# A change to a kernel

A Trainium2 kernel in Tile. Each change is traced through the code before it is run; then its result is given, and at the end why.

## The inputs

From the reference program:

~~~python
D_MODEL = 1024
BATCH = 1
SEQ = 1024
DEPTH = 2
N_A = DEPTH // 2
N_B = DEPTH - N_A
EXPAND = 2
A_WIDTH = EXPAND * D_MODEL
POOL_WINDOWS = (2, 4, 8, 16)
N_POOL_GROUPS = len(POOL_WINDOWS)
GROUP_WIDTH = A_WIDTH // N_POOL_GROUPS
HEAD_DIM = 64
N_HEADS = D_MODEL // HEAD_DIM
N_KV_HEADS = max(1, N_HEADS // 8)
GQA_GROUPS = N_HEADS // N_KV_HEADS
B_WIDTH = N_HEADS * HEAD_DIM
WINDOW = 128
BLOCK = 128
N_BUCKETS = 32
MAX_DISTANCE = 128
EPS = 1e-6
NEG_INF = -1e30
kernel_name = "yoco_pool_swa_sink_hybrid"
_drawn_inputs = setup_inputs
def setup_inputs(seed: int = 0) -> dict:
    key = jax.random.key(seed)
    ks = jax.random.split(key, 18)
    D, E, GW = D_MODEL, A_WIDTH, GROUP_WIDTH
    nrm = jax.random.normal
    f32 = jnp.float32
    return {
        "x": nrm(ks[0], (BATCH, SEQ, D), f32),
        "c": nrm(ks[1], (BATCH, D), f32),
        "norm_g": 1.0 + 0.05 * nrm(ks[2], (DEPTH, D), f32),
        "ada_w": 0.5 * D ** -0.5 * nrm(ks[3], (DEPTH, D, 3 * D), f32),
        "ada_b": 0.02 * nrm(ks[4], (DEPTH, 3 * D), f32),
        "a_w_in": D ** -0.5 * nrm(ks[5], (N_A, D, 2 * E), f32),
        "a_w_group": GW ** -0.5 * nrm(ks[6], (N_A, N_POOL_GROUPS, GW, GW), f32),
        "a_scale": 1.0 + 0.1 * nrm(ks[7], (N_A, E), f32),
        "a_w_out": E ** -0.5 * nrm(ks[8], (N_A, E, D), f32),
        "kv_norm_g": 1.0 + 0.05 * nrm(ks[9], (D,), f32),
        "kv_ada_w": 0.5 * D ** -0.5 * nrm(ks[10], (D, 2 * D), f32),
        "kv_ada_b": 0.02 * nrm(ks[11], (2 * D,), f32),
        "w_kv": D ** -0.5 * nrm(ks[12], (D, 2 * N_KV_HEADS * HEAD_DIM), f32),
        "b_w_in": D ** -0.5 * nrm(ks[13], (N_B, D, 2 * B_WIDTH), f32),
        "b_sinks": 0.5 * nrm(ks[14], (N_B, N_HEADS), f32),
        "b_w_out": B_WIDTH ** -0.5 * nrm(ks[15], (N_B, B_WIDTH, D), f32),
        "rel_bias": 0.5 * nrm(ks[16], (N_BUCKETS, N_HEADS), f32),
        "final_g": 1.0 + 0.05 * nrm(ks[17], (D,), f32),
    }
def setup_inputs(seed=0):
    import zlib
    import numpy as np
    out = dict(_drawn_inputs(seed))
    spreads = {}
    factors = {'norm_g': 3.9,
     'ada_b': 3.756,
     'a_scale': 2.896,
     'kv_norm_g': 8.0,
     'kv_ada_b': 8.0,
     'b_sinks': 64.0,
     'rel_bias': 3.267}
    for name, (base, spread) in spreads.items():
        noise = np.random.default_rng([zlib.crc32(name.encode()), seed]).standard_normal(out[name].shape)
        drawn = base * np.exp(spread * noise) if base else spread * noise
        out[name] = __import__('jax').numpy.asarray(drawn.astype(out[name].dtype))
    for name, factor in factors.items():
        out[name] = (out[name] * factor).astype(out[name].dtype)
    return out
~~~

## The kernel

This version passes the check below. Parts that the changes do not touch are left out, as marked.

~~~python
from contextlib import ExitStack
import numpy as np
import concourse.bacc as _bacc
import concourse.bass as bass
import concourse.tile as _tile
from concourse import mybir
from concourse.bass_utils import run_bass_kernel_spmd as _run
from concourse.masks import make_identity
from concourse._compat import with_exitstack
F32 = mybir.dt.float32
F32R = mybir.dt.float32r
AF = mybir.ActivationFunctionType
ALU = mybir.AluOpType
PSUM = bass.MemoryType.PSUM
P = 128
D = 1024
T = 1024
H = 512
KT = D // P
WINDOWS = (2, 4, 8, 16)
EPS = 1e-6
NEG = -1e30
PAD = 16
C_ADAB, C_NG, C_KVB, C_KVG, C_ASC, C_FG, C_SINK = 0, 48, 64, 80, 88, 104, 112
NPACK = 128
LAGS = (6.0, 6.0)
GAPS = (6.9, 6.9, 6.6, 6.6, 6.6, 6.6, 6.6, 6.6)
FIRST = 3.2
PREP = (2.6, 4.0, 2.5)
FINISH = (1.0, 0.5)
AFTER = (0.1, 0.8, 1.4)
STEP = (1.0, 1.75, 2.1)
LATE = 5
ADA = (0, 0, 0, 2, 4, 4, 4, 4, 4, 4, 1, 1, 1, 1, 0, 0)
STAGED = (0, 0, 0, 0, 0, 0, 1, 1, 2, 2, 1, 1, 1, 1, 1, 0)
ENDS = (0, 1, 3, 5, 7)
CONST_FILL = 44
SLOT_FILL = 32
@with_exitstack
def trunk(ctx, tc, xT, c, pack, ada_first, ada_rest, wu0_in, wg0_in, wa, wg, wao, wkv,
          wb, wbo, bias_in, outT):
    nc = tc.nc
    mm = nc.tensor.matmul
    cp = ctx.enter_context(tc.tile_pool(name="const", bufs=1))
    xp = ctx.enter_context(tc.tile_pool(name="xres", bufs=1))
    wp = ctx.enter_context(tc.tile_pool(name="wts", bufs=2))
    hp = ctx.enter_context(tc.tile_pool(name="hpool", bufs=8))
    sp = ctx.enter_context(tc.tile_pool(name="small", bufs=2))
    pp = ctx.enter_context(tc.tile_pool(name="psum", bufs=1, space=PSUM))
    kp = ctx.enter_context(tc.tile_pool(name="kept", bufs=1, space=bass.MemoryType.DRAM))
    BANKS = {"d": 4, "S": 2, "tp": 1, "o": 1}
    def bank(tag):
        return pp.tile([P, H], F32, tag=tag, name="ps_" + tag, bufs=BANKS[tag])
    pair_at = [1]
    def bank_pair():
        i = pair_at[0]
        pair_at[0] += 1
        return bank("d"), bank(("S", "tp", "S", "o")[i % 4])
    def half(q):
        return slice(q * H, (q + 1) * H)
    pk = cp.tile([P, NPACK], F32, name="pk")
    xt, xk = [], []
    def new_x():
        xt[:] = [xp.tile([P, 2, T], F32, tag="x", name="x", bufs=4) for _ in range(KT // 2)]
        xk[:] = [xt[k // 2][:, k % 2, :] for k in range(KT)]
    new_x()
    ident = cp.tile([P, P], F32, name="ident")
    make_identity(nc, ident)
    ones = cp.tile([P, 1], F32, name="ones")
    nc.vector.memset(ones, 1.0)
    invd = cp.tile([P, 1], F32, name="invd")
    nc.vector.memset(invd, 1.0 / D)
    mhalf = cp.tile([P, 8], F32, name="mhalf")
    nc.vector.memset(mhalf, -0.5)
    rcnt = cp.tile([P, 16], F32, name="rcnt")
    for i in range(16):
        nc.gpsimd.memset(rcnt[:, i:i + 1], float(np.float32(1.0) / np.float32(i + 1)))
    asch = cp.tile([P, 16], F32, name="asch")
    nsink = cp.tile([P, 16], F32, name="nsink")
    early = cp.tile([P, 1], F32, name="early")
    nc.scalar.activation(early, ones, AF.Exp)
    adac = cp.tile([P, 64], F32, name="adac")
    acol = cp.tile([P, 28], F32, name="acol")
    cp.tile([P, CONST_FILL], F32, name="fill")
    def split_w(raw):
        wh = wp.tile([P, 1024], F32R, tag="wh", name="wh")
        nc.scalar.copy(out=wh, in_=raw)
        wl = wp.tile([P, 1024], F32R, tag="wl", name="wl")
        nc.vector.tensor_sub(out=wl, in0=raw, in1=wh.bitcast(F32))
        return wh, wl
    def fetch(*srcs):
        r = []
        for src in srcs:
            r.append(wp.tile([P, 1024], F32, tag="raw", name="raw"))
            nc.sync.dma_start(r[-1], src)
        return r
    def load_w(src):
        return split_w(*fetch(src))
    kept_w, turns = {}, [0]
    def keep(key, hi, lo, queue=nc.sync):
        kept_w[key] = [kp.tile([P, 1024], F32, name="kw") for _ in range(2)]
        for dst, src in zip(kept_w[key], (hi, lo)):
            queue.dma_start(dst, src.bitcast(F32))
    def pair_tiles():
        tags = (("raw", "raw"), ("wh", "wl"), ("wh", "wl"))[turns[0] % 3]
        turns[0] += 1
        return [wp.tile([P, 1024], F32R, tag=t, name="w2") for t in tags]
    def rstd_stats(sq, n, more=None):
        st = bank("o")
        for i, t in enumerate((sq,) if more is None else (sq, more)):
            for j in range(n):
                mm(st[:, j:j + 1], t[:, j * P:(j + 1) * P], invd, start=i == 0 and j == 0,
                   stop=j == n - 1 and (i == 1 or more is None))
        v = sp.tile([P, 8], F32, tag="v", name="v")
        nc.vector.tensor_scalar_add(out=v[:, :n], in0=st[:, :n], scalar1=EPS)
        rs = sp.tile([P, 8], F32, tag="rs", name="rs")
        nc.gpsimd.tensor_tensor(out=rs[:, :n], in0=v[:, :n], in1=mhalf[:, :n], op=ALU.pow)
        return rs
    def rstd_spread(rs, n):
        bc = bank("tp")
        for j in range(n):
            mm(bc[:, j * P:(j + 1) * P], rs[:, j:j + 1].broadcast_to([P, P]), ident,
               start=True, stop=True)
        return bc
    def mod_h(xn, a, b, h):
        nc.scalar.activation(h, xn, AF.Identity, bias=b, scale=a)
    def mod_l(xn, a, b, h, l, f_eng=None, l_eng=None):
        if f_eng is nc.scalar:
            nc.scalar.activation(xn, xn, AF.Identity, bias=b, scale=a)
        else:
            nc.vector.tensor_scalar(out=xn, in0=xn, scalar1=a, scalar2=b,
                                    op0=ALU.mult, op1=ALU.add)
        (l_eng or nc.gpsimd).tensor_sub(out=l, in0=xn, in1=h.bitcast(F32))
    def split_mod(xn, a, b, h, l, f_eng=None):
        mod_h(xn, a, b, h)
        mod_l(xn, a, b, h, l, f_eng)
    def xn_tile(k, q, rb, xn=None):
        if xn is None:
            xn = sp.tile([P, H], F32, tag="xn", name="xn", bufs=5)
        nc.vector.tensor_mul(out=xn, in0=xk[k][:, half(q)], in1=rb)
        return xn
    sqh = [None, None]
    sq_t = {}
    def square_s(n, q):
        xs = xk[n][:, half(q)]
        if n == 0:
            sqh[q] = sp.tile([P, H], F32, tag="xn", name="sqh", bufs=5)
            nc.scalar.activation(sqh[q], xs, AF.Square)
        else:
            sq_t[n, q] = sp.tile([P, H], F32, tag="xn", name="sq", bufs=5)
            nc.scalar.activation(sq_t[n, q], xs, AF.Square)
    def square_a(n, q, add=None):
        if n:
            (add or nc.vector).tensor_add(out=sqh[q], in0=sqh[q], in1=sq_t.pop((n, q)))
    def square_add(n, q, add=None):
        square_s(n, q)
        square_a(n, q, add)
    def dense_mm(ps, w, off, acts, k, n):
        lh, ll = w[0][:, off + k * P:off + (k + 1) * P], w[1][:, off + k * P:off + (k + 1) * P]
        mm(ps, lh, acts(k, 0), start=k == 0, stop=False)
        mm(ps, lh, acts(k, 1), start=False, stop=False)
        mm(ps, ll, acts(k, 0), start=False, stop=k == n - 1)
    def passes(ps, w, off, acts, n, start=True, stop=True):
        for k in range(n):
            lh = w[0][:, off + k * P:off + (k + 1) * P]
            ll = w[1][:, off + k * P:off + (k + 1) * P]
            for s, (lhs, hl) in enumerate(((lh, 0), (lh, 1), (ll, 0))):
                for q, p in ps:
                    mm(p, lhs, acts(k, hl, q), start=start and k == 0 and s == 0,
                       stop=stop and k == n - 1 and s == 2)
    with ExitStack() as sa:
        ap = sa.enter_context(tc.tile_pool(name="apool", bufs=1))
        def tmp():
            return ap.tile([P, 2 * PAD + T], F32, tag="tmp", name="tmp", bufs=3)[:, :PAD + T]
        def unit(name, dtype=F32R, shape=(P, 2, 2, H)):
            return ap.tile(list(shape), dtype, tag="h", name=name, bufs=6)
        slots_at = []
        def slot(name):
            if not slots_at:
                slots_at.append(ap.tile([P, SLOT_FILL], F32, name="fill2"))
            return ap.tile([P, 2, H], F32R, tag="wo", name=name, bufs=4)
        dp = sa.enter_context(tc.tile_pool(name="dram", bufs=1, space=bass.MemoryType.DRAM))
        first_t = unit("first", F32, (P, 2, T))
        cact = ap.tile([P, T], F32, name="cact")
        nc.scalar.dma_start(cact[0:1, :], c)
        def ada_dot(raw, ca, col, bcol):
            nc.vector.tensor_tensor_reduce(
                out=raw, in0=raw, in1=ca, scale=0.5, scalar=pk[:, bcol:bcol + 1],
                op0=ALU.mult, op1=ALU.add, accum_out=adac[:, col:col + 1])
        rest_cols = ([(16 + i, C_ADAB + 16 + i) for i in range(8)]
                     + [(48 + i, C_KVB + i) for i in range(16)]
                     + [(24 + i, C_ADAB + 24 + i) for i in range(24)])
        rest_at = [0]
        def ada_step():
            if rest_at[0] < len(rest_cols):
                i = rest_at[0]
                raw = tmp()[:, :T]
                nc.sync.dma_start(raw, ada_rest[i])
                ada_dot(raw, cact, *rest_cols[i])
                rest_at[0] += 1
        def mod_scale(dst, sc, g, n=8):
            nc.vector.scalar_tensor_tensor(
                out=acol[:, dst:dst + n], in0=adac[:, sc:sc + n], scalar=1.0,
                in1=pk[:, g:g + n], op0=ALU.add, op1=ALU.mult)
        wgr = unit("wgr", F32, (P, 4, H))
        wgs = [hp.tile([P, 4, H], F32R, tag="h", name="wgs") for _ in range(2)]
        wus, w0 = [], [unit("w0") for _ in range(4)]
        second_t = ap.tile([P, 2, T], F32, tag="szu", name="second", bufs=1)
# ... lines 209 to 213 left out
        def fetch_c(ci, parts=(slice(0, T),)):
            nc.sync.dma_start(wgr[:, ci, :], wg0_in[ci])
            raws[ci] = wp.tile([P, 1024], F32, tag="raw", name="raw")
            for cols in parts:
                nc.sync.dma_start(raws[ci][:, cols], wu0_in[ci, :, cols])
        def fetch_x(q, ks):
            for k in ks:
                nc.sync.dma_start(xk[k][:, half(q)], xT[k * P:(k + 1) * P, half(q)])
        def fetch_ada(k):
            ads[k] = [wp.tile([P, T], F32, tag=t, name="ad") for t in ("wh", "wl")]
            for i in range(2):
                last = nc.sync.dma_start(ads[k][i], ada_first[k, :, i, :]).ins
            return last
        def split_wg(ci):
            nc.scalar.copy(out=wgs[0][:, ci, :], in_=wgr[:, ci, :])
            nc.gpsimd.tensor_sub(out=wgs[1][:, ci, :], in0=wgr[:, ci, :],
                                 in1=wgs[0][:, ci, :].bitcast(F32))
        def split_wu(ci, cols=slice(0, T)):
            if len(wus) <= ci:
                wus.append(hp.tile([P, 2, T], F32R, tag="h", name="wu"))
            w = wus[ci]
            nc.scalar.copy(out=w[:, 0, cols], in_=raws[ci][:, cols])
            nc.vector.tensor_sub(out=w[:, 1, cols], in0=raws[ci][:, cols],
                                 in1=w[:, 0, cols].bitcast(F32))
        def join_mm(m, ps, ci, passes=(0, 1, 2)):
            for s in passes:
                a, b = ((0, 0), (0, 1), (1, 0))[s]
                mm(ps, wus[ci][:, a, m * P:(m + 1) * P], wgs[b][:, ci, :],
                   start=ci == 0 and s == 0, stop=ci == 3 and s == 2)
        def joined_h(*ms):
            for m in ms:
                nc.scalar.copy(out=w0[m // 2][:, m % 2, 0, :], in_=jb[m])
        def joined_l(*ms):
            for m in ms:
                w = w0[m // 2][:, m % 2]
                nc.vector.tensor_sub(out=w[:, 1, :], in0=jb[m], in1=w[:, 0, :].bitcast(F32))
        def dots(k, i, gain=True):
            ada_dot(ads[k][i], cact, 8 * i + k, C_ADAB + 8 * i + k)
            if i and gain:
                gain_col(k)
        def gain_col(k):
            g = pk[:, C_NG + k:C_NG + k + 1]
            nc.scalar.activation(acol[:, k:k + 1], adac[:, 8 + k:9 + k], AF.Identity,
                                 bias=g, scale=g)
        blk, blk_k = {}, {}
        def block(k, q):
            c, i = k // 4, k % 4
            if (q, c) == (1, 0):
                if (k, q) not in blk_k:
                    t = slot("a21")
                    blk_k[k, q] = t[:, 0, :], t[:, 1, :]
            elif (k, q) not in blk_k:
                if (q, c, i // 2) not in blk:
                    blk[q, c, i // 2] = hp.tile([P, 2, 2, H], F32R, tag="h", name="ha")
                t = blk[q, c, i // 2]
                blk_k[k, q] = t[:, i % 2, 0, :], t[:, i % 2, 1, :]
            return blk_k[k, q]
        def first_parts(k, q):
            return (acol[:, k:k + 1], adac[:, k:k + 1], *block(k, q))
        def first_f(k, q):
            return xk[k][:, half(q)]
        def first_h(k, q):
            a, b, h, _ = first_parts(k, q)
            nc.vector.scalar_tensor_tensor(out=first_f(k, q), in0=first_f(k, q), scalar=a,
                                           in1=rbs[q], op0=ALU.mult, op1=ALU.mult)
            nc.scalar.activation(h, first_f(k, q), AF.Identity, bias=b, scale=1.0)
        def first_l(k, q):
            _, b, h, l = first_parts(k, q)
            nc.vector.scalar_tensor_tensor(out=l, in0=first_f(k, q), scalar=b,
                                           in1=h.bitcast(F32), op0=ALU.add, op1=ALU.subtract)
        psu = {}
        def first_mm(k, q, passes=(0, 1, 2)):
            if k == 0 and 0 in passes:
                for i in range(4):
                    psu[i, q] = bank(("d", ("tp", "o", "S", "S")[i])[q])
            order = [(s, i) for s in passes for i in range(4)]
            if (k, q) == (KT - 1, 1):
                order.sort(key=lambda e: e[1])
            for s, i in order:
                w, hl = ((0, 0), (1, 0), (0, 1))[s]
                mm(psu[i, q], w0[k // 2][:, k % 2, w, i * P:(i + 1) * P], block(k, q)[hl],
                   start=k == 0 and s == 0, stop=k == KT - 1 and s == 2)
        sq2 = [[t[:, 1, half(i)] for i in range(2)] for t in (first_t, second_t)]
        sqs = {}
        def squares(q, *ks):
            for n in ks:
                if n < 2:
                    sqs[n, q] = sq2[q][n]
                elif n % 2 == 0:
                    t = tmp()
                    sqs[n, q], sqs[n + 1, q] = t[:, half(0)], t[:, half(1)]
                nc.scalar.activation(sqs[n, q], xk[n][:, half(q)], AF.Square)
        def adds(q, *ks):
            for n in ks:
                s = sq2[q][n % 2]
                nc.vector.tensor_add(out=s, in0=s, in1=sqs[n, q])
        def fold(q):
            nc.vector.tensor_add(out=sq2[q][0], in0=sq2[q][0], in1=sq2[q][1])
            return sq2[q][0]
        ET = mybir.EngineType
        with tc.manual_schedule(engines={ET.PE, ET.Activation, ET.DVE, ET.Pool, ET.SP}):
            fetch_c(0, (half(0), half(1)))
            nc.sync.dma_start(pk, pack)
# ... lines 317 to 325 left out
            def warm(n):
                for _ in range(n):
                    mm(warm_bank[:, :P], ident, ident, start=True, stop=True)
            def join_all(ci, ms=range(6), s=(0, 1, 2)):
                for m in ms:
                    join_mm(m, jb[m], ci, s)
# ... lines 332 to 408 left out
            for k in (4, 1, 5, 2, 6, 3, 7):
                if k == 3:
                    first_raw = fetch(wa[16])
                if k != 4:
                    last_load = fetch_ada(k)
# ... lines 414 to 425 left out
        last = [next(i for i in reversed(traced) if i.engine == e)
                for e in (ET.Activation, ET.DVE, ET.Pool)] + [last_load]
        ring = [0]
        def next_bank():
            i = ring[0]
            ring[0] += 1
            return bank(("d", "tp", "d", "o", "d", "S", "d", "S")[i % 8])
        def gemm_full(w, off, acts, n):
            ps = next_bank(), next_bank()
            passes(list(enumerate(ps)), w, off, acts, n)
            return ps
        def shifted(name="u"):
            u = tmp()
            nc.gpsimd.memset(u[:, 0:PAD], 0.0)
            return u
        def pooled(g, u):
# ... lines 442 to 448 left out
            fix = ap.tile([P, 16], F32, tag="fix", name="fix", bufs=2)
# ... lines 450 to 459 left out
        def pool_split(g, ct, u):
            cur = pooled(g, u)
            p = pts[ct] = xp.tile([P, 2, T], F32R, tag="x", name="p", bufs=4)
            nc.scalar.copy(out=p[:, 0, :], in_=cur)
            nc.vector.tensor_sub(out=p[:, 1, :], in0=cur, in1=p[:, 0, :].bitcast(F32))
        sums_t = [[], [], [], []]
        def sum_part(i, j, hl):
            return sums_t[i][j // 2][:, j % 2, hl, :]
        def block_sums(j):
            if j % 2 == 0:
                for i in range(4):
                    sums_t[i].append(hp.tile([P, 2, 2, H], F32R, tag="h", name="hs") if i == 0
# ... lines 472 to 489 left out
        def weight_blocks(raws):
            ws = [None] * 7
            def new(i):
                t = (wp.tile([P, 2, H], F32R, tag=("wh", "wl")[i in (1, 5)], name="ws")
                     if i in (0, 1, 4, 5) else slot("ws"))
                ws[i] = t
            for i in (0, 1, 2, 6, 3, 4, 5):
                new(i)
            full = lambda: sp.tile([P, H], F32, tag="xn", name="tw", bufs=5)
            b11, b21 = raws[0][:, half(0)], raws[0][:, half(1)]
            b12, b22 = raws[1][:, half(0)], raws[1][:, half(1)]
            def split(i, src):
                nc.scalar.copy(out=ws[i][:, 0, :], in_=src)
                nc.vector.tensor_sub(out=ws[i][:, 1, :], in0=src, in1=ws[i][:, 0, :].bitcast(F32))
            def diff(a, b):
                t = full()
                nc.vector.tensor_sub(out=t, in0=a, in1=b)
                return t
# ... lines 508 to 516 left out
            split(6, t4)
            return ws
        def product(ps, w, acts, start):
            for k in range(4):
                lh, ll = w[:, 0, k * P:(k + 1) * P], w[:, 1, k * P:(k + 1) * P]
                for s, (lhs, hl) in enumerate(((lh, 0), (lh, 1), (ll, 0))):
                    mm(ps, lhs, acts(k, hl), start=start and k == 0 and s == 0,
                       stop=k == 3 and s == 2, skip_group_check=True)
        def pair_products(ws, evac):
            b_acts = lambda q, c: lambda k, hl: block(4 * c + k, q)[hl]
            s_acts = lambda i: lambda k, hl: sum_part(i, k, hl)
            def seed(src):
                ps = next_bank()
                with tc.high_priority():
                    nc.scalar.copy(out=ps, in_=src)
                return ps
            a, e = next_bank(), next_bank()
            product(a, ws[0], b_acts(0, 0), True)
            b = seed(a)
            product(e, ws[1], s_acts(0), True)
            p5 = sp.tile([P, H], F32, tag="xn", name="p5", bufs=5)
            with tc.high_priority():
                nc.scalar.copy(out=p5, in_=e)
            product(a, ws[2], s_acts(1), False)
            c = seed(a)
            product(b, ws[3], b_acts(0, 1), False)
            evac(0, 0, b, None)
            product(a, ws[4], s_acts(2), False)
            d = seed(a)
            evac(1, 1, a, p5)
            product(c, ws[5], s_acts(3), False)
            evac(1, 0, c, p5)
            product(d, ws[6], b_acts(1, 1), False)
            evac(0, 1, d, None)
        def take_u(u, q, ps, more):
            dst = u[:, PAD + q * H:PAD + (q + 1) * H]
            if more is None:
                nc.scalar.copy(out=dst, in_=ps)
            else:
                nc.vector.tensor_add(out=dst, in0=ps, in1=more)
        def take_z(sz, q, ps, more):
            if more is not None:
                nc.vector.tensor_add(out=ps, in0=ps, in1=more)
            nc.scalar.activation(sz[:, half(q)], ps, AF.Tanh, scale=0.5)
            nc.vector.scalar_tensor_tensor(
                out=sz[:, half(q)], in0=sz[:, half(q)], scalar=1.0, in1=ps,
                op0=ALU.add, op1=ALU.mult)
        def residual(n, q, ps, col):
            xs = xk[n][:, half(q)]
            nc.vector.scalar_tensor_tensor(out=xs, in0=ps, scalar=adac[:, col + n:col + n + 1],
                                           in1=xs, op0=ALU.mult, op1=ALU.add)
        kept_g = [dp.tile([P, T], F32, name=f"kept_g{i}") for i in range(14)]
        kept_y = [dp.tile([P, T], F32, name=f"kept_y{i}") for i in range(4)]
        z_acts = lambda k, hl, q: block(k, q)[hl]
        def gated(i, ys, sz):
            gf = tmp()[:, :T] if ys[1] is None else ys[1]
            for q in range(2):
                nc.vector.scalar_tensor_tensor(
                    out=gf[:, half(q)], in0=ys[0][q], scalar=asch[:, i:i + 1],
                    in1=sz[:, half(q)], op0=ALU.mult, op1=ALU.mult)
            if i < 14:
                nc.sync.dma_start(kept_g[i], gf)
            return gf
        def sz_tile():
            return ap.tile([P, 2, T], F32, tag="szu", name="sz", bufs=1)
        def pool_first(i):
            u = shifted()
            for q in range(2):
                take_u(u, q, psu[i, q], None)
            nc.sync.dma_start(kept_y[i], pooled(0, u))
        gate_tiles = [None]
        def first_gate(d, w):
            ps = gemm_full(w, 0, z_acts, KT)
            if d % 2 == 0:
                gate_tiles[0] = sz_tile()
            sz = gate_tiles[0][:, d % 2, :]
            for q in range(2):
                take_z(sz, q, ps[q], None)
            y = tmp()[:, :T]
            nc.sync.dma_start(y, kept_y[d])
            gated(d, ([y[:, half(q)] for q in range(2)], y), sz)
        def plain_u(g, ct, w):
            ps = gemm_full(w, 0, z_acts, KT)
            u = shifted()
            for q in range(2):
                take_u(u, q, ps[q], None)
            pool_split(g, ct, u)
        def pair_w(kind, g, j):
            if kind == "Y":
                return load_w(wg[g, j])
            t = (16 if kind == "Z" else 0) + 4 * g + 2 * j
            return weight_blocks(fetch(wa[t], wa[t + 1]))
        steps = [("U", 1, 1)]
        for g in range(1, 4):
            if g > 1:
                steps += [("U", g, 0), ("U", g, 1)]
            steps += [("Z", g, 0), ("Y", g, 0), ("Z", g, 1), ("Y", g, 1)]
        with ExitStack() as after:
            for ins in last:
                after.enter_context(tc.issue_after(ins))
            with tc.manual_schedule(engines={ET.PE, ET.Activation, ET.DVE, ET.Pool}):
                w = split_w(*first_raw)
                pool_first(0)
                pool_first(1)
                for d in range(4):
                    nxt = load_w(wa[16 + d + 1] if d < 3 else wa[4])
                    if d in (1, 2):
                        pool_first(d + 1)
                    block_sums(d)
                    first_gate(d, w)
                    w = nxt
                nxt = load_w(wa[5])
                plain_u(1, 0, w)
                plain_u(1, 1, nxt)
        g_parts, g_units = {}, {}
        def split_g(k, raws):
            if k % 2 == 0:
                g_units[0] = hp.tile([P, 2, 2, H], F32R, tag="h", name="gh")
                if k < 12:
                    g_units[1] = unit("gh")
                elif k == 12:
                    g_units[1] = ap.tile([P, 2, 2, H], F32R, tag="szu", name="gh", bufs=1)
            for q in range(2):
                t = slot("gh") if q == 1 and k >= 14 else g_units[q][:, k % 2]
                g_parts[k, q] = t[:, 0, :], t[:, 1, :]
                nc.scalar.copy(out=t[:, 0, :], in_=raws[q])
                nc.vector.tensor_sub(out=t[:, 1, :], in0=raws[q], in1=t[:, 0, :].bitcast(F32))
        def gather(*ks):
            for k in ks:
                if k % 2 or k in (4, 6):
                    raws = [sp.tile([P, H], F32, tag="xn", name="gr", bufs=5) for _ in range(2)]
                    for q in range(2):
                        nc.sync.dma_start(raws[q], kept_g[k][:, half(q)])
                else:
                    raw = tmp()[:, :T]
                    nc.sync.dma_start(raw, kept_g[k])
                    raws = [raw[:, half(q)] for q in range(2)]
                split_g(k, raws)
        def again_x(*ks):
            for k in ks:
                for q in range(2):
                    nc.sync.dma_start(xk[k][:, half(q)], xT[k * P:(k + 1) * P, half(q)])
        with tc.manual_schedule(engines={ET.PE}):
            nxt = pair_w(*steps[0])
            for i, (kind, g, j) in enumerate(steps):
                w, nxt = nxt, pair_w(*steps[i + 1]) if i + 1 < len(steps) else None
                if kind == "U":
                    parts = []
                    pair_products(w, lambda *args: parts.append(args))
                    for t in (1, 0):
                        u = shifted()
                        for tt, q, ps, more in parts:
                            if tt == t:
                                take_u(u, q, ps, more)
                        pool_split(g, 2 * j + t, u)
                elif kind == "Z":
                    gate_tiles[0] = sz = sz_tile()
                    pair_products(w, lambda t, q, ps, more: take_z(sz[:, t, :], q, ps, more))
                    for _ in range(5 * j if g < 3 else 0):
                        ada_step()
                    if (g, j) == (3, 1):
                        gather(0, 1, 2, 3)
                else:
                    for t in range(2):
                        ps = gemm_full(w, t * 512, lambda k, hl, q: pts[k][:, hl, half(q)], 4)
                        gf = gated(4 * g + 2 * j + t, (ps, None), gate_tiles[0][:, t, :])
                        if (g, j) == (3, 1):
                            split_g(14 + t, [gf[:, half(q)] for q in range(2)])
                    for _ in range(2 if g < 3 else 0):
                        ada_step()
            def half_w(n, hf):
                return load_w(wao[n, hf])
            def g_acts(hf):
                return lambda k, hl, q: g_parts[8 * hf + k, q][hl]
            order = ([(0, 0), (1, 0), (0, 1), (1, 1)]
                     + [(n, hf) for n in range(2, KT) for hf in range(2)])
            ws, outs = {}, {}
            staged = [1, 8, 9, 2, 3, 10, 11, 4, 5, 12, 13]
            stage_hi = []
            def stage():
                i = staged.pop(0)
                raw = tmp()[:, :1024]
                nc.gpsimd.dma_start(raw, wb[i])
                hi = stage_hi[len(staged) % 2].rearrange("p a c -> p (a c)")
                nc.scalar.copy(out=hi, in_=raw)
                lo = raw.bitcast(F32R)
                nc.vector.tensor_sub(out=lo, in0=raw, in1=hi.bitcast(F32))
                keep(("b", i), hi, lo, nc.gpsimd)
            ws[0, 0] = half_w(0, 0)
            gather(4, 5, 6, 7)
            for i, (n, hf) in enumerate(order):
                if i + 1 < len(order):
                    ws[order[i + 1]] = half_w(*order[i + 1])
                if i == 0:
                    gather(8, 9)
                    new_x()
                    again_x(0)
                    gather(10, 11, 12, 13)
                elif i < 8:
                    again_x(i)
                qs = (0, 1) if n < LATE else (0,)
                if hf == 0:
                    outs[n] = [next_bank() for _ in qs]
                passes([(q, outs[n][q]) for q in qs], ws[n, hf], 0, g_acts(hf), KT,
                       hf == 0, hf == 1)
                for _ in range(ADA[i]):
                    ada_step()
                if STAGED[i] and not stage_hi:
                    stage_hi += [slot("stage") for _ in range(2)]
                for _ in range(STAGED[i]):
                    stage()
                if hf == 1:
                    for q in qs:
                        residual(n, q, outs[n][q], 16)
                    for q in qs:
                        square_add(n, q)
            assert rest_at[0] == len(rest_cols) and not staged
            mod_scale(8, 56, C_KVG)
            mod_scale(16, 32, C_NG + 8)
        late = list(range(LATE, KT))[::-1]
        def last_chunk(i):
            n, c = late[i // 4], i % 4
            if c == 0:
                got[n] = bank(("S", "d")[i // 4 % 2])
            passes([(1, got[n])], ws[n, c // 2], (c % 2) * 512,
                   lambda k, hl, q: g_parts[4 * c + k, q][hl], 4, c == 0, c == 3)
        class Modulated:
            act = False
            def __init__(self, q, rb, a0, shift):
                self.q, self.rb, self.a0, self.shift, self.tiles = q, rb, a0, shift, []
                self.xn = {}
            def fold_h(self, k, f):
                if k % 2 == 0:
                    self.tiles.append(hp.tile([P, 2, 2, H], F32R, tag="h", name="hm"))
                a, b, h = self.args(k)
                self.xn[k] = f
                nc.vector.scalar_tensor_tensor(out=f, in0=xk[k][:, half(self.q)], scalar=a,
                                               in1=self.rb, op0=ALU.mult, op1=ALU.mult)
                nc.scalar.activation(h, f, AF.Identity, bias=b, scale=1.0)
            def fold_l(self, k):
                _, b, h = self.args(k)
                nc.vector.scalar_tensor_tensor(
                    out=self.tiles[k // 2][:, k % 2, 1, :], in0=self.xn.pop(k), scalar=b,
                    in1=h.bitcast(F32), op0=ALU.add, op1=ALU.subtract)
            def step(self, k):
                self.step_h(k)
                self.step_l(k)
            def args(self, k):
                a, b = self.a0 + k, self.shift + k
                return acol[:, a:a + 1], adac[:, b:b + 1], self.tiles[k // 2][:, k % 2, 0, :]
            def step_h(self, k, xn=None):
                if k % 2 == 0:
                    self.tiles.append(hp.tile([P, 2, 2, H], F32R, tag="h", name="hm"))
                self.xn[k] = xn_tile(k, self.q, self.rb, xn)
                mod_h(self.xn[k], *self.args(k))
            def step_l(self, k, l_eng=None):
                mod_l(self.xn.pop(k), *self.args(k), self.tiles[k // 2][:, k % 2, 1, :],
                      nc.scalar if self.act else None,
                      l_eng)
            def __call__(self, k, i, q=0):
                return self.tiles[k // 2][:, k % 2, i, :]
        rb = slot("rb")[:, 0, :].bitcast(F32)
        hk0 = Modulated(0, rb, 8, 48)
        h10 = Modulated(0, rb, 16, 24)
        got = {}
        plan = []
        def at(t, f, *args):
            plan.append((t, len(plan), f, args))
        def put(k, f, *args):
            got[k] = f(*args)
        def step_h(m, k):
            if k % 2 == 0:
                got["xn"] = tmp()
            m.fold_h(k, got["xn"][:, half(k % 2)])
        def get_raw(key, src):
            lraw[key] = fetch(src)[0]
        def take_h(key):
            w = (ws if isinstance(key, tuple) else got)[key] = [
                wp.tile([P, 1024], F32R, tag=t, name=t) for t in ("wh", "wl")]
            nc.scalar.copy(out=w[0], in_=lraw[key])
        def take_l(key):
            w = (ws if isinstance(key, tuple) else got)[key]
            nc.vector.tensor_sub(out=w[1], in0=lraw.pop(key), in1=w[0].bitcast(F32))
            if key in again:
                keep(again[key], *w)
        lraw = {}
        again = {"wk": ("kv", 0), "wv": ("kv", 1), "wq": ("b", 0)}
        NT = 12 * 0.2157
        nl = 4 * len(late)
        weights = ([((n, hf), wao[n, hf]) for n in late[1:] for hf in range(2)]
                   + [("wk", wkv[0]), ("wv", wkv[1]), ("wq", wb[0])])
        for i, (key, src) in enumerate(weights):
            t = NT * 2 * (i + 1)
            at(t - 4 * NT + 1.31 if i > 1 else -1.0, get_raw, key, src)
            at(t + 0.05, take_h, key)
            at(t + 1.3, take_l, key)
        for i in range(nl):
            at(NT * i, last_chunk, i)
            if i % 4 == 3:
                t, n = NT * (i + 1), late[i // 4]
                at(t + AFTER[0], lambda n: residual(n, 1, got[n], 16), n)
                at(t + AFTER[1], square_s, n, 1)
                at(t + AFTER[2], square_a, n, 1)
        at(NT - 0.01, lambda: put("st", rstd_stats, sqh[0], 4))
        at(2 * NT - 0.01, lambda: nc.scalar.copy(out=rb, in_=rstd_spread(got["st"], 4)))
        for i in range(16):
            m = (hk0, h10)[i // 8]
            t = 2 * NT + STEP[0] + STEP[1] * i
            at(t, step_h, m, i % 8)
            at(t + STEP[2], m.fold_l, i % 8)
        for j, w in enumerate(("wk", "wv")):
            for k in range(KT):
                def kv_mm(j, k, w):
                    if k == 0:
                        got["ps" + w] = bank("d")
                    dense_mm(got["ps" + w], got[w], 0, hk0, k, KT)
                at(NT * nl + NT * 2 * j + NT / 4 * k, kv_mm, j, k, w)
        with tc.manual_schedule(engines={ET.PE, ET.Activation, ET.DVE, ET.Pool}):
            for _, _, f, args in sorted(plan, key=lambda e: e[:2]):
                f(*args)
    bp = ctx.enter_context(tc.tile_pool(name="bpool", bufs=1))
    bias = bp.tile([P, 16, P], F32, name="bias")
    nc.scalar.dma_start(bias, bias_in)
    tri = bp.tile([P, 2, P], mybir.dt.int8, name="tri")
# ... lines 841 to 843 left out
    KH = [bp.tile([P, T], F32R, name=f"KH{i}") for i in range(2)]
    KL = [bp.tile([P, T], F32R, name=f"KL{i}") for i in range(2)]
    VS = bp.tile([P, 16, 2, 64], F32R, name="VS")
    KSTEP = 3 * 0.2133
    def gemm_steps(w, off, acts, n, done, cols=H):
        ps = bank("d")[:, :cols]
        for k in range(n):
            dense_mm(ps, w, off, acts, k, n)
            yield KSTEP * cols / H
        done(ps)
    def keys(q, hk, ps=None):
        def done(ps):
            cols = half(q)
            for kv in range(2):
                a, b = slice(kv * 64, kv * 64 + 64), slice((1 - kv) * 64, (1 - kv) * 64 + 64)
                nc.scalar.copy(out=KH[kv][a, cols], in_=ps[a, :])
                nc.scalar.copy(out=KH[kv][b, cols], in_=ps[a, :])
                hs = KH[kv][a, cols].bitcast(F32)
                nc.vector.tensor_sub(out=KL[kv][a, cols], in0=ps[a, :], in1=hs)
                nc.vector.tensor_sub(out=KL[kv][b, cols], in0=ps[a, :], in1=hs)
        if ps is not None:
            return done(ps)
        return ("kv", 0), lambda w: gemm_steps(w, 0, hk, KT, done)
    vts = {}
    def values(q, hk, ps=None):
        def done(ps):
            vts[q] = bp.tile([P, H], F32, tag="ol", name="vt", bufs=1)
            nc.scalar.copy(out=vts[q], in_=ps)
        if ps is not None:
            return done(ps)
        return ("kv", 1), lambda w: gemm_steps(w, 0, hk, KT, done)
    def values_split(q):
        def run(w):
            ps = bank("d")
            for j in range(4):
                nc.tensor.transpose(ps[:, j * P:(j + 1) * P], vts[q][:, j * P:(j + 1) * P], ident)
            pv = ps.rearrange("p (s c) -> p s c", c=64)
            vh, vl = VS[:, q * 8:q * 8 + 8, 0, :], VS[:, q * 8:q * 8 + 8, 1, :]
            nc.scalar.copy(out=vh, in_=pv)
            nc.vector.tensor_sub(out=vl, in0=pv, in1=vh.bitcast(F32))
            yield 0.43
        return None, run
    qts, szs = {}, {}
    def queries(q, r, j, h1):
        def run(w):
            if j == 0:
                pool, tag, bufs = (bp, "q2", 2) if r < 2 else (hp, "h", 8)
                qts[q, r] = pool.tile([P, 2, 2, H], F32R, tag=tag, name="qt", bufs=bufs)
            qt = qts[q, r]
            def done(ps):
                for e in range(2):
                    a, b = slice(e * 64, e * 64 + 64), slice((1 - e) * 64, (1 - e) * 64 + 64)
                    nc.scalar.activation(qt[a, j, e, :], ps[a, :], AF.Copy, scale=0.125)
                    nc.vector.scalar_tensor_tensor(
                        out=qt[b, j, e, :], in0=ps[a, :], scalar=0.125,
                        in1=qt[a, j, e, :].bitcast(F32), op0=ALU.mult, op1=ALU.subtract)
            yield from gemm_steps(w, 0, h1, KT, done)
        return ("b", 2 * r + j), run
    def gates(q, r, j, h1):
        def run(w):
            if j == 0:
                szs[q, r, "tile"] = bp.tile([P, 2, H], F32, tag="szb", name="szb", bufs=2)
            sz = szs[q, r, "tile"]
            def done(ps):
                nc.scalar.activation(sz[:, j, :], ps, AF.Tanh, scale=0.5)
                nc.vector.scalar_tensor_tensor(out=sz[:, j, :], in0=sz[:, j, :], scalar=1.0,
                                               in1=ps, op0=ALU.add, op1=ALU.mult)
                if j == 1:
                    szs[q, r] = sz
            yield from gemm_steps(w, 0, h1, KT, done)
        return ("b", 8 + 2 * r + j), run
    done_blocks = set()
    def attend(q, r, b):
# ... lines 917 to 919 left out
        pt = bp.tile([P, 4, P + 8], F32, tag="P", name="pt", bufs=2)
        nc.gpsimd.tensor_copy(out=pt[:, :, P:P + 1],
                              in_=nsink[:, 4 * r:4 * r + 4].unsqueeze(2))
        nm = sp.tile([P, 4], F32, tag="nm", name="nm")
        den = sp.tile([P, 4], F32, tag="den", name="den")
# ... lines 925 to 954 left out
        cur = bp.tile([P, 2, H], F32R, tag="ph", name="cur", bufs=2)
# ... lines 956 to 958 left out
        if b:
            prev = bp.tile([P, 2, H], F32R, tag="pp", name="prev", bufs=1)
# ... lines 961 to 968 left out
        yield LAGS[1]
        while (q, r) not in szs:
            yield KSTEP
        sz = szs[q, r]
        o = bank("o")
        for x, (blk, ph) in enumerate(parts):
            v = VS[:, 2 * blk + kv].rearrange("p x c -> p (x c)")
            mm(o, v, ph[:, 0], start=x == 0, stop=False)
            mm(o, v, ph[:, 1], start=False, stop=x == len(parts) - 1)
        ol = bp.tile([P, H], F32, tag="ol", name="ol", bufs=1)
        nc.scalar.activation(ol[0:64, :], o[64:128, :], AF.Copy, scale=0.5)
        of = bp.tile([P, 2 * P], F32, tag="of", name="of", bufs=1)
# ... lines 981 to 985 left out
        of = of.rearrange("p (j c) -> p j c", c=P)
# ... lines 987 to 991 left out
    def out_part(q, part, n2):
        def run(w):
            acts = lambda k, i: qts[q, 2 * part + k // 2][:, k % 2, i, :]
            for i in range(2):
                n = 2 * n2 + i
                def done(ps):
                    residual(n, q, ps, 40)
                    if part == 1:
                        square_add(n, q, nc.gpsimd)
                yield from gemm_steps(w, i * 512, acts, 4, done)
        return ("o", part, n2), run
    def bare(f):
        def run(w):
            f()
            yield 0.1
        return None, run
    state = {}
    sqq = {}
    def out_quarter(c, n2):
        def run(w):
            acts = lambda k, i: qts[1, 2 + k // 2][:, k % 2, i, c * 256:(c + 1) * 256]
            for i in range(2):
                n = 2 * n2 + i
                xs = xk[n][:, H + c * 256:H + (c + 1) * 256]
                def done(ps):
# ... lines 1017 to 1019 left out
                    if n == 0:
                        sqq[c] = bp.tile([P, 2, 256], F32, tag="ol" if c else "rb1",
# ... lines 1022 to 1025 left out
                    else:
                        nc.scalar.activation(sq[:, 1, :], xs, AF.Square)
                        if n < KT - 1:
                            nc.vector.tensor_add(out=sq[:, 0, :], in0=sq[:, 0, :],
                                                 in1=sq[:, 1, :])
# ... lines 1031 to 1034 left out
    def load_any(key):
        stays = key[0] == "o" and key[1] == 1
        if stays:
            t = hp.tile([P, 2, T], F32R, tag="h", name="wo")
            w = t[:, 0, :], t[:, 1, :]
            last_w.append(w)
        else:
            w = pair_tiles()
# ... lines 1043 to 1045 left out
        else:
            raw = bp.tile([P, 1024], F32, tag="raw1", name="raw1", bufs=2)
            nc.sync.dma_start(raw, (wb if key[0] == "b" else wbo)[key[1:]])
            nc.scalar.copy(out=w[0], in_=raw)
            nc.vector.tensor_sub(out=w[1], in0=raw, in1=w[0].bitcast(F32))
            if not stays:
                keep(key, *w)
        return w
    def stats_quarter(c):
        def f():
            state["rs"] = rstd_stats(sqq[c][:, 0, :], 2, sqq[c][:, 1, :])
        return bare(f)
    def finish(t0, n, gap):
        ts = slice(t0, t0 + n * P)
        def gen():
            bc = rstd_spread(state["rs"], n)[:, :n * P]
            if gap:
                rb = sp.tile([P, H], F32, tag="xn", name="rbf", bufs=5)
                nc.scalar.copy(out=rb[:, :n * P], in_=bc)
                bc = rb[:, :n * P]
            k0 = 0
            for k in range(KT):
                xs = xk[k][:, ts]
                if n == 4:
# ... lines 1070 to 1079 left out
        def f():
            if gap:
                push(clock[0], gen())
            else:
                for _ in gen():
                    pass
        return bare(f)
    def stats(q):
        def f():
            state["rs"] = rstd_stats(sqh[q], 4)
        return bare(f)
    def norm_second():
        state["rb"] = bp.tile([P, H], F32, tag="rb1", name="rb1", bufs=1)
        nc.scalar.copy(out=state["rb"], in_=rstd_spread(state["rs"], 4))
# ... lines 1094 to 1098 left out
    def push(t, gen):
        events.append((t, len(done_events), gen))
        done_events.append(0)
        events.sort(key=lambda e: e[:2])
    done_events = []
    def advance():
        t, _, gen = events.pop(0)
        lag = next(gen, None)
        if lag is not None:
            push(max(clock[0], t) + lag, gen)
    def start(q, r, gap):
        def f():
            t = max(clock[0] + FIRST, last_start[0] + gap)
            for b in range(4):
                push(t + gap * b, attend(q, r, 4 * q + b))
            last_start[0] = t + gap * 3
        return bare(f)
    def prepare(m, ks, gap):
        def gen():
            if m.rb is None:
                m.rb, m.act = state["rb"], True
            for k in ks:
                m.step(k)
                yield gap
        return bare(lambda: push(clock[0], gen()))
    def ready(q, part):
        def f():
            need = {(q, r, 4 * q + b) for r in (2 * part, 2 * part + 1) for b in range(4)}
            while not need <= done_blocks:
                advance()
        return bare(f)
    def project(q, r, h1, gap, after_first=()):
        return [queries(q, r, 0, h1), *after_first, queries(q, r, 1, h1), start(q, r, gap),
                gates(q, r, 0, h1), gates(q, r, 1, h1)]
    def project_out(q, part):
        return [ready(q, part)] + [out_part(q, part, n2) for n2 in range(4)]
    keys(0, hk0, got["pswk"])
    values(0, hk0, got["pswv"])
    specs = [
# ... lines 1138 to 1153 left out
        project_out(1, 0)[4],
        ready(1, 1),
        *[out_quarter(0, n2) for n2 in range(4)],
        out_quarter(1, 0), stats_quarter(0), out_quarter(1, 1), finish(H, 2, FINISH[1]),
        out_quarter(1, 2), out_quarter(1, 3),
        stats_quarter(1), finish(H + 256, 2, 0),
    ]
    with tc.manual_schedule(engines={mybir.EngineType.PE}):
        srcs = [i for i, sp_ in enumerate(specs) if sp_[0] is not None]
        loaded = {srcs[0]: got["wq"], srcs[1]: load_any(specs[srcs[1]][0])}
        for i, (src, run) in enumerate(specs):
            if src is not None:
                nxt = srcs.index(i) + 2
                if nxt < len(srcs):
                    loaded[srcs[nxt]] = load_any(specs[srcs[nxt]][0])
            for cost in run(loaded.pop(i, None)):
                clock[0] += cost
                while events and events[0][0] <= clock[0]:
                    advance()
        while events:
            advance()
def t5_slot_buckets():
    n = (np.arange(128)[:, None] - np.arange(128)[None, :]) % 128
    large = 16 + (np.log(np.maximum(n, 1) / 16) / np.log(128 / 16) * 16).astype(np.int32)
    return np.where(n < 16, n, np.minimum(large, 31)).astype(np.int32)
def kernel(x, c, norm_g, ada_w, ada_b, a_w_in, a_w_group, a_scale, a_w_out,
# ... lines 1180 to 1184 left out
    def cols(v):
        return v.reshape(-1, P).T
    pack = ct(np.concatenate([
        cols(ada_b), cols(norm_g), cols(f(kv_ada_b)), cols(f(kv_norm_g)), cols(f(a_scale)),
        cols(f(final_g)), np.repeat(f(b_sinks).reshape(1, 16), P, axis=0)], axis=1))
    at0 = ada_w[0].T.reshape(3, KT, P, D)
    at1 = ada_w[1].T.reshape(24, P, D)
    kvt = f(kv_ada_w).T.reshape(16, P, D)
    w_in, w_g, w_o = f(a_w_in)[0], f(a_w_group)[0], f(a_w_out)[0]
    ntile = lambda w: w.reshape(w.shape[0] // P, P, w.shape[1] // P, P).transpose(2, 1, 0, 3)
    arrays = dict(
# ... lines 1196 to 1203 left out
        wg=ct(w_g.reshape(4, 4, P, 2, 2, P).transpose(0, 3, 2, 4, 1, 5)).reshape(4, 2, P, 1024),
        wao=ct(w_o.reshape(2, 8, P, 8, P).transpose(3, 0, 2, 1, 4)).reshape(8, 2, P, 1024),
        wkv=ct(ntile(f(w_kv))).reshape(2, P, 1024),
        wb=ct(ntile(f(b_w_in)[0])).reshape(16, P, 1024),
# ... lines 1208 to 1213 left out
    aps = [nc.dram_tensor(k, a.shape, mybir.dt.from_np(a.dtype), kind="ExternalInput").ap()
           for k, a in arrays.items()]
    out = nc.dram_tensor("out", (D, T), F32, kind="ExternalOutput").ap()
    with _tile.TileContext(nc) as tc:
        trunk(tc, *aps, out)
    if not nc.is_finalized():
        nc.finalize()
    r = _run(nc, [arrays], core_ids=[0])
    return ct(r.results[0]["out"].T).reshape(1, T, D)
~~~

## The check

Each version is built for the chip and then run in the instruction-level simulator with its race detector on. The run must end, and the outputs must be finite and agree with the reference within bounds. A version can fail by a data race, a semaphore race, a deadlock, NaN or inf, wrong values, a read of memory that it has not written, or a refusal by the build. The simulator fills memory that was never written with NaN and refuses most reads of bytes that still belong to an earlier tile. Tile gives a tile its slot at its first write; tiles of one tag take their slots in the order in which the code first writes them, while other ready work may be reordered; a deadlock over slots is found when the kernel is built.

## Change 1, to the kernel above

~~~diff
--- before.py
+++ after.py
@@ -32,7 +32,8 @@
 STEP = (1.0, 1.75, 2.1)
 LATE = 5
 ADA = (0, 0, 0, 2, 4, 4, 4, 4, 4, 4, 1, 1, 1, 1, 0, 0)
-STAGED = (0, 0, 0, 0, 0, 0, 1, 1, 2, 2, 1, 1, 1, 1, 1, 0)
+BESIDE = 6
+STAGED = (0, 0, 0, 0, 0, 0, 1, 2, 2, 1, 1, 1, 1, 1, 1, 0)
 ENDS = (0, 1, 3, 5, 7)
 CONST_FILL = 44
 SLOT_FILL = 32
@@ -692,44 +693,63 @@
                      + [(n, hf) for n in range(2, KT) for hf in range(2)])
             ws, outs = {}, {}
             staged = [1, 8, 9, 2, 3, 10, 11, 4, 5, 12, 13]
-            stage_hi = []
-            def stage():
+            def stage_load():
                 i = staged.pop(0)
                 raw = tmp()[:, :1024]
                 nc.gpsimd.dma_start(raw, wb[i])
-                hi = stage_hi[len(staged) % 2].rearrange("p a c -> p (a c)")
+                return i, raw, stage_hi[len(staged) % 2].rearrange("p a c -> p (a c)")
+            def stage_split(i, raw, hi):
                 nc.scalar.copy(out=hi, in_=raw)
                 lo = raw.bitcast(F32R)
                 nc.vector.tensor_sub(out=lo, in0=raw, in1=hi.bitcast(F32))
                 keep(("b", i), hi, lo, nc.gpsimd)
             ws[0, 0] = half_w(0, 0)
             gather(4, 5, 6, 7)
-            for i, (n, hf) in enumerate(order):
-                if i + 1 < len(order):
-                    ws[order[i + 1]] = half_w(*order[i + 1])
+            def out_half(i):
+                n, hf = order[i]
+                qs = (0, 1) if n < LATE else (0,)
+                if hf == 0:
+                    outs[n] = [next_bank() for _ in qs]
+                passes([(q, outs[n][q]) for q in qs], ws[n, hf], 0, g_acts(hf), KT,
+                       hf == 0, hf == 1)
+                if hf == 1:
+                    for q in qs:
+                        residual(n, q, outs[n][q], 16)
+                    for q in qs:
+                        square_add(n, q)
+            for i in range(BESIDE):
+                ws[order[i + 1]] = half_w(*order[i + 1])
                 if i == 0:
                     gather(8, 9)
                     new_x()
                     again_x(0)
                     gather(10, 11, 12, 13)
-                elif i < 8:
+                else:
                     again_x(i)
-                qs = (0, 1) if n < LATE else (0,)
-                if hf == 0:
-                    outs[n] = [next_bank() for _ in qs]
-                passes([(q, outs[n][q]) for q in qs], ws[n, hf], 0, g_acts(hf), KT,
-                       hf == 0, hf == 1)
                 for _ in range(ADA[i]):
                     ada_step()
-                if STAGED[i] and not stage_hi:
-                    stage_hi += [slot("stage") for _ in range(2)]
+                out_half(i)
+        with tc.manual_schedule(engines={ET.PE, ET.Activation, ET.DVE, ET.Pool, ET.SP}):
+            stage_hi = [slot("stage") for _ in range(2)]
+            raw = fetch(wao[order[BESIDE + 1]])
+            loaded = []
+            for i in range(BESIDE, len(order)):
+                if i + 1 < len(order):
+                    ws[order[i + 1]] = split_w(*raw)
+                if i + 2 < len(order):
+                    raw = fetch(wao[order[i + 2]])
+                if i < KT:
+                    again_x(i)
+                ready, loaded = loaded, []
                 for _ in range(STAGED[i]):
-                    stage()
-                if hf == 1:
-                    for q in qs:
-                        residual(n, q, outs[n][q], 16)
-                    for q in qs:
-                        square_add(n, q)
+                    loaded.append(stage_load())
+                for _ in range(ADA[i]):
+                    ada_step()
+                for r in ready:
+                    stage_split(*r)
+                out_half(i)
+            for r in loaded:
+                stage_split(*r)
             assert rest_at[0] == len(rest_cols) and not staged
             mod_scale(8, 56, C_KVG)
             mod_scale(16, 32, C_NG + 8)
~~~

### Trace

1. Hunks in order.
 - Constants: `BESIDE = 6` is new. `STAGED` changes from (…1,1,2,2,1…) to 1 at i=6, 2 at i=7, 2 at i=8, then 1 for i=9..14.
 - `stage()` is divided. `stage_load` pops an index, takes a `tmp()` tile (tag "tmp", 3 slots) and issues a gpsimd DMA. `stage_split` does the ACT copy, the DVE subtract and the `keep` DMAs on gpsimd.
 - `out_half(i)` wraps the bank allocation, `passes`, `residual` and `square_add`.
 - The loop for i=0..5 keeps the PE-only manual schedule, and `out_half` now follows the `ada_step` calls.
 - The loop for i=6..15 moves into a manual schedule over PE, ACT, DVE, Pool and SP. It has its own `fetch`/`split_w` pipeline (tags "raw", "wh", "wl"), the staging loads, `ada_step`, the deferred splits and `out_half`.
 - A last drain of `loaded`, then the assert and `mod_scale` inside the new block.

2. Count of staged items. The new `STAGED` sums to 1+2+2+6 = 11, and `staged` has 11 entries. The `rest_cols` list has 8+16+24 = 48 entries. Before the output loop, Z with j=1 for g=1,2 gives 10 steps and Y for g=1,2 gives 4·2 = 8, so 18. `ADA` sums to 2+24+4 = 30. 18+30 = 48, so the assert holds.

3. Weight pipeline. The first loop at i=5 sets `ws[order[6]]`. Then `raw = fetch(wao[order[7]])`, which is `wao[3, 1]`. At i=6, `split_w(*raw)` makes `ws[order[7]]` and `fetch` takes order[8]. At i=14, `ws[order[15]]` is made and no further fetch occurs. At i=15 neither occurs. Every `ws` key is written before its `out_half`. The "raw" tag has 2 slots; each fetched tile is read by a `split_w` traced before the fetch two places later, so no wait points forward.

4. Weight slots "wh"/"wl", 2 each. At i=6 `split_w` writes order[7] while order[6] is live; the earlier order[5] was used by `out_half(5)`, traced before. At i=7 order[8] takes the slot of order[6], whose matmuls came in `out_half(6)`. This closes. The later reads of `ws[n, hf]` in `last_chunk` for n=7 use order[14] and order[15], the last two, as before.

5. x tiles. `again_x(i)` runs for i=1..5 in the first loop and i=6,7 (`i < KT`) in the second. `residual(n, …)` in `out_half(6)` and `out_half(7)` concerns n=3, loaded at i=3. All eight are loaded before their use.

6. Stage tiles. `stage_hi` is two `slot("stage")` tiles of tag "wo" (4 slots), viewed as [P, 1024]. The `gh` slots of k=14,15 hold two more. That fits 4. Within one DVE or ACT queue the hi tile is rewritten two stages later, ordered by Tile against the keep DMA. `hi` is F32R written by the ACT copy, legal for SBUF.

7. Names. `ready` and `loaded` are rebound later by `def ready(q, part)` and `loaded = {…}` before those uses. `raw` in the enclosing function is not read by `stage_load`, which has its own local. No shadowing harm.

8. The question for the "tmp" tag: how many tiles are live at once now that the split is a trip later? The definition is `ap.tile([P, 2 * PAD + T], F32, tag="tmp", name="tmp", bufs=3)`. Both `stage_load` and `ada_step` draw from it. A staged tile is released only after its final accessor, which is the `keep` DMA reading `lo = raw.bitcast(F32R)`, inside `stage_split`.

9. Trip i=6. `ready` is [], `loaded` receives one tile, call it A. `ADA[6]` = 4 steps follow: each takes a tile, the SP DMA fills it and `ada_dot` on DVE frees it. Two slots rotate. No split is run. A stays live.

10. Trip i=7. `ready, loaded = loaded, []` gives ready=[A]. `STAGED[7]` = 2, so `stage_load` makes B and C. Slots now held: A, B, C, all three. Next in program order comes `for _ in range(ADA[i]): ada_step()` with `ADA[7]` = 4. `rest_at` is 18+2+4+4+4 = 32 here, below 48, so the step really emits a DMA. Its tile D needs a fourth slot.

11. Who frees one for D? A's accessors are in `stage_split(*r)`, traced after all four `ada_step` calls. B and C are split only in trip 8. Could A's split run ahead of the steps? The split's `nc.vector.tensor_sub` is on DVE, and DVE is listed in `tc.manual_schedule(engines={ET.PE, ET.Activation, ET.DVE, ET.Pool, ET.SP})`, so its order is the written one. D's `ada_dot` (`nc.vector.tensor_tensor_reduce`) stands before it on DVE.

12. The cycle: D's SP load waits for A's slot; A's release waits for its `keep` DMA, which waits for A's `tensor_sub`; that subtract waits behind D's `ada_dot` on DVE; `ada_dot` waits for D's load. Nothing outside these instructions frees a slot, since B and C are even later.

13. Does the old order have it? There `ada_step` came first and `stage()` loaded and split at once, with at most one unsplit tile at a time, and only PE was held to written order. The pressure is new.

14. Trip i=8 would repeat it more strongly: B and C are live, `STAGED[8]` = 2 asks for two tiles, and the second `stage_load` on Pool would wait for B, whose `keep` stands later on the same Pool order. From i=10 on, one ready, one loaded and one ada tile fit in three.

15. Weighing. The counts of step 2, the weights, the x tiles and the hi tiles all close. The tmp cycle of step 12 depends on printed lines only: 3 slots, a deferred split and in-order DVE. It holds on every schedule, and the builder, which allocates slots while scheduling, should find it. No value is computed before that, so the forecast is a slot deadlock at build.

Verdict before the run: it deadlocks (chance of passing: 4 in 100).

### Result

The version deadlocked.

~~~text
DeadlockException: Deadlock detected!
Tile tmp_3941 (needed by I-3942, InstDMACopy from kernel.py::199) is waiting for a slot of tag 'tmp' (without tag= or offset=, a tile's tag is its name) of pool 'apool' (bufs=3); all of that tag's slots are held by tmp_3865, tmp_3937, tmp_3939.
If the tiles on a line above must be live at the same time, raise bufs= for their tag or give some of them another tag.
  line 1237, in kernel: with _tile.TileContext(nc) as tc:
~~~

## Trying a fix

Steps 10 to 12 found this. `tmp_3941`, written by `I-3942` at line 199 (the load in `ada_step`), is their D; `tmp_3865`, `tmp_3937` and `tmp_3939` are A, B and C. Splitting `ready` before the loads also closes trip 8 of step 14.

~~~diff
--- before.py
+++ after.py
@@ -742,10 +742,10 @@
                     again_x(i)
                 ready, loaded = loaded, []
+                for r in ready:
+                    stage_split(*r)
                 for _ in range(STAGED[i]):
                     loaded.append(stage_load())
                 for _ in range(ADA[i]):
                     ada_step()
-                for r in ready:
-                    stage_split(*r)
                 out_half(i)
             for r in loaded:
~~~

At most two loaded tiles and one `ada_step` tile are now unsplit together, which fits three slots. Each `tmp` request waits only for a `keep` or an `ada_dot` written earlier, so the cycle closes; each split still comes a trip after its load. The counts 11 and 48 stay. The remaining risk is a second fault, in space or ordering, in the region newly held to written order on five engines. Chance of passing: 85 in 100.

The patched version passed the check.

The run confirms that the patch cures the deadlock for the check; the patched version was not run on a chip. It keeps each split a trip after its load, but a trip's staging loads now stand behind the `keep` DMAs of the previous trip's tiles on Pool, and its `ada_dot` calls behind their `tensor_sub` instructions on DVE. The forecast's "newly held to written order on five engines" is wrong: PE was already held, so four are new.

## Why change 1 failed

A request for a tile deadlocks when every release that could serve it must itself wait for that request. Here the wait passes through DVE, which is held to written order: A's `tensor_sub` stands behind the `ada_dot` that reads D. The three slots come from the code and the message, the order from the `tc.manual_schedule` line. Before the change, each stage was loaded and split in one call, so in the written order no unsplit tile was carried over the `ada_step` calls, and only PE was held.

On a chip. The build stops while the instructions are being ordered, so no program exists and nothing reaches a chip.

The trace in hindsight. The forecast of the trace was right, with the right cause; steps 8 to 12 decided it.

Step 5 is false in "`residual(n, …)` in `out_half(6)` and `out_half(7)` concerns n=3": order[6] is (3, 0), so `out_half(6)` calls no `residual`; only `out_half(7)` does. Its conclusion stands.

The result settles the doubt of step 11, whether the split could run ahead. Step 14's second cycle at i=8 was not shown by a run of its own. The patched version lacks it, because B and C are split before the new loads. The verdict did not rest on left-out lines.

To carry over. When a load and its consumer are separated by a loop trip inside a manual schedule, count the tiles of that tag alive at the busiest trip, other users included. Check that the release which must serve a request does not wait, through the written order of a held engine or otherwise, for an instruction that waits for that request.
